# Four-bank rotation for the FFN down projection, and a new split of the final scaling between engines

A Trainium2 kernel in raw Bass, reviewed for correctness before it was run.

## The reference

~~~python
import math
import jax, jax.numpy as jnp
from jax import lax
import numpy as np
D_MODEL = 2048
BATCH = 1
SEQ = 512
DEPTH = 1
MEM_LEN = 256
N_HEADS_A = 8
N_KV_A = 2
HEAD_DIM_A = 128
ATTN_WIDTH = N_HEADS_A * HEAD_DIM_A
KV_WIDTH = N_KV_A * HEAD_DIM_A
IDX_HEADS = 16
IDX_DIM = 64
TOPK_MAX = 256
BLOCK_Q = 128
REL_BUCKETS = 32
REL_MAX_DIST = 128
SSM_WIDTH = D_MODEL // 4
SSM_GROUP = 16
SSM_GROUPS = SSM_WIDTH // SSM_GROUP
SSM_STATE = 64
X_HEADS = 4
X_HEAD_DIM = 128
X_WIDTH = X_HEADS * X_HEAD_DIM
D_FF = (11 * D_MODEL) // 4
CONV_WIDTH = 3
EPS = 1e-6
IN_SPLITS = (ATTN_WIDTH, KV_WIDTH, KV_WIDTH, IDX_HEADS * IDX_DIM, IDX_DIM, IDX_HEADS, SSM_WIDTH, D_MODEL, D_MODEL)
IN_COLS = sum(IN_SPLITS)
kernel_name = "hybrid_dsa_s5_gated_block"
def rms_norm(x, g):
    xf = x.astype(jnp.float32)
    y = xf * lax.rsqrt(jnp.mean(xf * xf, axis=-1, keepdims=True) + EPS)
    return (y * g.astype(jnp.float32)).astype(x.dtype)
def t5_bucket(n):
    n = jnp.maximum(n, 0)
    max_exact = REL_BUCKETS // 2
    nf = jnp.maximum(n, 1).astype(jnp.float32)
    large = max_exact + (jnp.log(nf / max_exact) / math.log(REL_MAX_DIST / max_exact)
                         * (REL_BUCKETS - max_exact)).astype(jnp.int32)
    large = jnp.minimum(large, REL_BUCKETS - 1)
    return jnp.where(n < max_exact, n, large)
def sparse_attention(q, k, v, qi, ki, wi, rel_bias):
    B, S = q.shape[0], q.shape[1]
    nb = S // BLOCK_Q
    k_sel = min(TOPK_MAX, S // 4)
    grp = N_HEADS_A // N_KV_A
    scale = HEAD_DIM_A ** -0.5
    neg = jnp.finfo(jnp.float32).min
    key_pos = jnp.arange(S, dtype=jnp.int32)
    def to_blocks(a):
        return jnp.moveaxis(a.reshape((B, nb, BLOCK_Q) + a.shape[2:]), 1, 0)
    starts = jnp.arange(nb, dtype=jnp.int32) * BLOCK_Q
    def one_block(args):
        qb, qib, wib, start = args
        q_pos = start + jnp.arange(BLOCK_Q, dtype=jnp.int32)
        causal = key_pos[None, :] <= q_pos[:, None]
        dots = jnp.einsum('bqhd,bsd->bqhs', qib, ki)
        idx_score = jnp.einsum('bqh,bqhs->bqs', wib, jax.nn.relu(dots)).astype(jnp.float32)
        idx_score = jnp.where(causal[None], idx_score, -jnp.inf)
        _, sel = lax.top_k(idx_score, k_sel)
        k_g = jax.vmap(lambda kk, ii: kk[ii])(k, sel)
        v_g = jax.vmap(lambda vv, ii: vv[ii])(v, sel)
        qg = qb.reshape(B, BLOCK_Q, N_KV_A, grp, HEAD_DIM_A)
        logits = jnp.einsum('bqhgd,bqnhd->bqhgn', qg, k_g).astype(jnp.float32) * scale
        dist = q_pos[None, :, None] - sel
        bias = rel_bias[t5_bucket(dist)].astype(jnp.float32)
        bias = bias.reshape(B, BLOCK_Q, k_sel, N_KV_A, grp).transpose(0, 1, 3, 4, 2)
        valid = (dist >= 0)[:, :, None, None, :]
        logits = jnp.where(valid, logits + bias, neg)
        p = jax.nn.softmax(logits, axis=-1).astype(v.dtype)
        out = jnp.einsum('bqhgn,bqnhd->bqhgd', p, v_g)
        return out.reshape(B, BLOCK_Q, ATTN_WIDTH)
    outs = lax.map(one_block, (to_blocks(q), to_blocks(qi), to_blocks(wi), starts))
    return jnp.moveaxis(outs, 0, 1).reshape(B, S, ATTN_WIDTH)
def s5_branch(u, lam_re, lam_im, log_dt, b_re, b_im, c_re, c_im, d_skip, w_glu, b_glu):
    B, S, _ = u.shape
    ug = u.reshape(B, S, SSM_GROUPS, SSM_GROUP).astype(jnp.float32)
    dt = jnp.exp(log_dt.astype(jnp.float32))[:, None]
    lr = lam_re.astype(jnp.float32)
    li = lam_im.astype(jnp.float32)
    mag = jnp.exp(lr * dt)
    ar = mag * jnp.cos(li * dt)
    ai = mag * jnp.sin(li * dt)
    den = lr * lr + li * li
    nr = ar - 1.0
    coef_r = (nr * lr + ai * li) / den
    coef_i = (ai * lr - nr * li) / den
    br = b_re.astype(jnp.float32)
    bi = b_im.astype(jnp.float32)
    bbar_re = coef_r[..., None] * br - coef_i[..., None] * bi
    bbar_im = coef_r[..., None] * bi + coef_i[..., None] * br
    bu_re = jnp.einsum('bsgc,gpc->bsgp', ug, bbar_re)
    bu_im = jnp.einsum('bsgc,gpc->bsgp', ug, bbar_im)
    a_re = jnp.broadcast_to(ar, bu_re.shape)
    a_im = jnp.broadcast_to(ai, bu_im.shape)
    def combine(left, right):
        a1r, a1i, b1r, b1i = left
        a2r, a2i, b2r, b2i = right
        return (a2r * a1r - a2i * a1i,
                a2r * a1i + a2i * a1r,
                a2r * b1r - a2i * b1i + b2r,
                a2r * b1i + a2i * b1r + b2i)
    _, _, xr, xi = lax.associative_scan(combine, (a_re, a_im, bu_re, bu_im), axis=1)
    y = (jnp.einsum('bsgp,gcp->bsgc', xr, c_re.astype(jnp.float32))
         - jnp.einsum('bsgp,gcp->bsgc', xi, c_im.astype(jnp.float32))
         + d_skip.astype(jnp.float32) * ug)
    y = y.reshape(B, S, SSM_WIDTH).astype(u.dtype)
    g = jax.nn.gelu(y)
    return g * jax.nn.sigmoid(g @ w_glu + b_glu)
def cross_attention(h, mem_n, wq, wkv, wo):
    B, S, _ = h.shape
    M = mem_n.shape[1]
    q = (h @ wq).reshape(B, S, X_HEADS, X_HEAD_DIM)
    k, v = jnp.split(mem_n @ wkv, 2, axis=-1)
    k = k.reshape(B, M, X_HEADS, X_HEAD_DIM)
    v = v.reshape(B, M, X_HEADS, X_HEAD_DIM)
    logits = jnp.einsum('bshd,bmhd->bhsm', q, k).astype(jnp.float32) * (X_HEAD_DIM ** -0.5)
    p = jax.nn.softmax(logits, axis=-1).astype(v.dtype)
    out = jnp.einsum('bhsm,bmhd->bshd', p, v).reshape(B, S, X_WIDTH)
    return out @ wo
def conv_ffn(u, w_up, conv_w, conv_b, w_down):
    hdn = u @ w_up
    c = hdn.shape[-1]
    hdn = lax.conv_general_dilated(hdn, conv_w[:, None, :].astype(hdn.dtype), window_strides=(1,),
                                   padding=[(CONV_WIDTH - 1, 0)],
                                   dimension_numbers=('NWC', 'WIO', 'NWC'),
                                   feature_group_count=c) + conv_b
    a, b = jnp.split(hdn, 2, axis=-1)
    return (jax.nn.silu(a) * b) @ w_down
def setup_inputs(seed: int = 0) -> dict:
    key = jax.random.key(seed)
    ks = jax.random.split(key, 32)
    L = DEPTH
    f32 = jnp.float32
    def nrm(k, shape, scale):
        return jax.random.normal(k, shape, f32) * scale
    def gain(k, shape):
        return 1.0 + 0.02 * jax.random.normal(k, shape, f32)
    lam_re = -0.5 + 0.01 * jax.random.normal(ks[5], (L, SSM_GROUPS, SSM_STATE), f32)
    lam_im = (math.pi * jnp.arange(SSM_STATE, dtype=f32))[None, None, :] \
        + 0.01 * jax.random.normal(ks[6], (L, SSM_GROUPS, SSM_STATE), f32)
    uu = jax.random.uniform(ks[7], (L, SSM_GROUPS), f32)
    log_dt = math.log(1e-3) + uu * (math.log(1e-1) - math.log(1e-3))
    return {
        'x': nrm(ks[0], (BATCH, SEQ, D_MODEL), 1.0),
        'mem': nrm(ks[1], (BATCH, MEM_LEN, D_MODEL), 1.0),
        'rel_bias': nrm(ks[2], (REL_BUCKETS, N_HEADS_A), 0.1),
        'norm_mix': gain(ks[3], (L, D_MODEL)),
        'w_in': nrm(ks[4], (L, D_MODEL, IN_COLS), D_MODEL ** -0.5),
        'ssm_lambda_re': lam_re,
        'ssm_lambda_im': lam_im,
        'ssm_log_dt': log_dt,
        'ssm_b_re': nrm(ks[8], (L, SSM_GROUPS, SSM_STATE, SSM_GROUP), (2 * SSM_GROUP) ** -0.5),
        'ssm_b_im': nrm(ks[9], (L, SSM_GROUPS, SSM_STATE, SSM_GROUP), (2 * SSM_GROUP) ** -0.5),
        'ssm_c_re': nrm(ks[10], (L, SSM_GROUPS, SSM_GROUP, SSM_STATE), (2 * SSM_STATE) ** -0.5),
        'ssm_c_im': nrm(ks[11], (L, SSM_GROUPS, SSM_GROUP, SSM_STATE), (2 * SSM_STATE) ** -0.5),
        'ssm_d': nrm(ks[12], (L, SSM_GROUPS, SSM_GROUP), 1.0),
        'ssm_w_glu': nrm(ks[13], (L, SSM_WIDTH, SSM_WIDTH), SSM_WIDTH ** -0.5),
        'ssm_b_glu': nrm(ks[14], (L, SSM_WIDTH), 0.02),
        'w_branch_a': nrm(ks[15], (L, ATTN_WIDTH, D_MODEL), ATTN_WIDTH ** -0.5),
        'w_branch_b': nrm(ks[16], (L, SSM_WIDTH, D_MODEL), SSM_WIDTH ** -0.5),
        'w_out': nrm(ks[17], (L, D_MODEL, D_MODEL), D_MODEL ** -0.5),
        'norm_cross': gain(ks[18], (L, D_MODEL)),
        'norm_mem': gain(ks[19], (L, D_MODEL)),
        'w_cross_q': nrm(ks[20], (L, D_MODEL, X_WIDTH), D_MODEL ** -0.5),
        'w_cross_kv': nrm(ks[21], (L, D_MODEL, 2 * X_WIDTH), D_MODEL ** -0.5),
        'w_cross_o': nrm(ks[22], (L, X_WIDTH, D_MODEL), X_WIDTH ** -0.5),
        'norm_ffn': gain(ks[23], (L, D_MODEL)),
        'w_up': nrm(ks[24], (L, D_MODEL, 2 * D_FF), D_MODEL ** -0.5),
        'ffn_conv_w': nrm(ks[25], (L, CONV_WIDTH, 2 * D_FF), CONV_WIDTH ** -0.5),
        'ffn_conv_b': nrm(ks[26], (L, 2 * D_FF), 0.02),
        'w_down': nrm(ks[27], (L, D_FF, D_MODEL), D_FF ** -0.5),
        'norm_final': gain(ks[28], (D_MODEL,)),
    }
def reference(x, mem, rel_bias, norm_mix, w_in, ssm_lambda_re, ssm_lambda_im, ssm_log_dt,
              ssm_b_re, ssm_b_im, ssm_c_re, ssm_c_im, ssm_d, ssm_w_glu, ssm_b_glu,
              w_branch_a, w_branch_b, w_out, norm_cross, norm_mem, w_cross_q, w_cross_kv,
              w_cross_o, norm_ffn, w_up, ffn_conv_w, ffn_conv_b, w_down, norm_final):
    B, S, _ = x.shape
    offsets = [int(o) for o in np.cumsum(IN_SPLITS)[:-1]]
    idx_w_scale = (IDX_HEADS * IDX_DIM) ** -0.5
    for l in range(DEPTH):
        u = rms_norm(x, norm_mix[l])
        q, k, v, qi, ki, wi, s_in, g_a, g_b = jnp.split(u @ w_in[l], offsets, axis=-1)
        y_a = sparse_attention(
            q.reshape(B, S, N_HEADS_A, HEAD_DIM_A),
            k.reshape(B, S, N_KV_A, HEAD_DIM_A),
            v.reshape(B, S, N_KV_A, HEAD_DIM_A),
            qi.reshape(B, S, IDX_HEADS, IDX_DIM), ki, wi * idx_w_scale, rel_bias)
        y_b = s5_branch(s_in, ssm_lambda_re[l], ssm_lambda_im[l], ssm_log_dt[l], ssm_b_re[l],
                        ssm_b_im[l], ssm_c_re[l], ssm_c_im[l], ssm_d[l], ssm_w_glu[l], ssm_b_glu[l])
        z = jax.nn.sigmoid(g_a) * (y_a @ w_branch_a[l]) + jax.nn.sigmoid(g_b) * (y_b @ w_branch_b[l])
        x = x + z @ w_out[l]
        x = x + cross_attention(rms_norm(x, norm_cross[l]), rms_norm(mem, norm_mem[l]),
                                w_cross_q[l], w_cross_kv[l], w_cross_o[l])
        x = x + conv_ffn(rms_norm(x, norm_ffn[l]), w_up[l], ffn_conv_w[l], ffn_conv_b[l], w_down[l])
    return rms_norm(x, norm_final)
_drawn_inputs = setup_inputs
def setup_inputs(seed=0):
    import zlib
    import numpy as np
    out = dict(_drawn_inputs(seed))
    spreads = {}
    factors = {'rel_bias': 6.751,
     'norm_mix': 4.491,
     'ssm_lambda_re': 64.0,
     'ssm_lambda_im': 36.664,
     'ssm_log_dt': 37.528,
     'ssm_b_re': 50.816,
     'ssm_b_im': 52.56,
     'ssm_c_re': 51.016,
     'ssm_c_im': 50.936,
     'ssm_b_glu': 8.0,
     'norm_cross': 8.0,
     'norm_mem': 8.0,
     'norm_ffn': 3.911,
     'ffn_conv_b': 4.023,
     'norm_final': 7.462}
    for name, (base, spread) in spreads.items():
        noise = np.random.default_rng([zlib.crc32(name.encode()), seed]).standard_normal(out[name].shape)
        drawn = base * np.exp(spread * noise) if base else spread * noise
        out[name] = __import__('jax').numpy.asarray(drawn.astype(out[name].dtype))
    for name, factor in factors.items():
        out[name] = (out[name] * factor).astype(out[name].dtype)
    return out
~~~

## The kernel before

This version passed the check below.

Parts that the change does not touch are left out, as marked.

~~~python
from contextlib import ExitStack, contextmanager
import numpy as np
import concourse.bass as bass
from concourse import mybir
F32 = mybir.dt.float32
F32R = mybir.dt.float32r
ALU = mybir.AluOpType
ACT = mybir.ActivationFunctionType
AX_X = mybir.AxisListType.X
P = 128
D = 2048
T = 512
KD = D // P
QT = T // P
M = 256
MT = M // P
HEADS, KVH, DH = 8, 2, 128
IH, ID = 16, 64
TOPK = min(256, T // 4)
BUCKETS = 32
SSM = D // 4
SB = SSM // P
GROUPS, GC, GP = 32, 16, 64
ST = GROUPS * GP // P
TPB = ST // SB
XH = 4
DFF = 11 * D // 4
FB = DFF // P
CH = 4
NCH = FB // CH
EPS = 1e-6
NEG = -1.0e30
LOWEST = -3.0e38
UT = 4
RING = 4
QS = float(DH) ** -0.5
WSCALE = float(IH * ID) ** -0.5
TWO_PI = 6.283185307179586
C1 = 6.28125
C2 = float(np.float32(TWO_PI - C1))
ROUND = 12582912.0
GELU_C = 2.0 * (2.0 / np.pi) ** 0.5
FLO = 32
FHI = T // FLO
KEYS = [P * (t + 1) for t in range(QT)]
OFF = [sum(KEYS[:t]) for t in range(QT)]
KOFF = [sum(T - P * j for j in range(t)) for t in range(QT)]
PAIRS = sum(KEYS)
PARAMS = [("g_mix", KD), ("g_cross", KD), ("g_mem", KD), ("g_ffn", KD), ("g_final", KD),
          ("ident", P), ("causal", P), ("lam_re", ST), ("lam_im", ST), ("log_dt", ST),
          ("b_glu", SB), ("d_skip", SB), ("conv_b", 2 * FB), ("conv_w", 2 * FB * 3)]
PCOL = {}
_at = 0
for _name, _n in PARAMS:
    PCOL[_name] = (_at, _n)
    _at += _n
NPARAM = _at
SPAN = T + P
PI_IN = 3.1415925
N_SPLIT_BEFORE_Q = 1 + 8 + KVH
N_SPLIT_BEFORE_B = N_SPLIT_BEFORE_Q + HEADS + SB
N_SPLIT_BEFORE_XQ = N_SPLIT_BEFORE_B + XH
UNITS_BEFORE_OUT = (1 + 8 + 2 * KVH + SB + HEADS) * (KD // UT) + KD * (KD // UT + 2) + KD * (KD // UT) + SB + KD
FIRST_POOL_CUT = (1 + 8) * (KD // UT) + 4
UNITS_D = KD // UT
N_UNITS = ((1 + 8 + 4 + 4 + 8) * UNITS_D + 16 * (UNITS_D + 2) + 16 * UNITS_D + SB + 16 + 16 * UNITS_D
           + 4 * UNITS_D + KD + 4 * UNITS_D + 16 + 2 * FB * UNITS_D + NCH * 16)
class Count:
    def __init__(self, const=0, terms=()):
        self.const, self.terms = const, tuple(terms)
    def plus(self, k):
        return Count(self.const + k, self.terms)
    def times(self, k):
        return Count(self.const * k, [(r, f * k) for r, f in self.terms])
    def value(self):
        v = self.const
        for register, factor in self.terms:
            v = register * factor + v
        return v
class Tally:
    def __init__(self, eng):
        self.eng, self.at = eng, {}
    def now(self, name):
        return self.at.setdefault(name, Count())
    def move(self, name, k=1):
        self.at[name] = self.now(name).plus(k)
    def value(self, name):
        return self.now(name).value()
    def next(self, name, k=1):
        self.move(name, k)
        return self.value(name)
    def due(self, name, k=1):
        self.move(name, k)
        c = self.now(name)
        assert c.const > 0 or not c.terms, name
        return c.const > 0
    def register(self, name):
        c = self.now(name)
        return self.eng.snap(self.eng.to_reg(c.value())) if c.terms else c.value()
    def add(self, name):
        self.move(name)
        return 1
    @contextmanager
    def loop(self, trips, **per):
        start = dict(self.at)
        with self.eng.Fori(0, trips) as i:
            for name, k in per.items():
                c = start.get(name, Count())
                self.at[name] = Count(c.const, c.terms + ((i, k),))
            yield i
            for name, c in self.at.items():
                moved = c.const - start.get(name, Count()).const
                assert moved == per.get(name, 0), (name, moved, per.get(name, 0))
        for name, k in per.items():
            self.at[name] = start.get(name, Count()).plus(k * trips)
def layer(nc, wstream, xt, memt, params, b_re, b_im, c_re, c_im, rel, onehot, strips, out):
    ctx = ExitStack()
    with ctx:
        def sb(name, shape, dt=F32, on=ctx):
            return on.enter_context(nc.sbuf_tensor(name, [P] + list(shape), dt))
# ... lines 121 to 184 left out
                cost, sint = sb("cost", [T], F32, f), sb("sint", [T], F32, f)
                wr, wi = sb("wr", [T], F32, f), sb("wi", [T], F32, f)
                zr, zi = sb("zr", [T], F32, f), sb("zi", [T], F32, f)
                rot = sb("rot", [T], F32, f)
                u_now = sb("u_now", [T], F32, f)
                bb_now = sb("bb_now", [2, P], F32, f)
                c_now = sb("c_now", [2, TPB, 2 * GC], F32, f)
        with ExitStack() as e:
            g_hi, g_lo = sb("g_hi", [SB, T], F32R, e), sb("g_lo", [SB, T], F32R, e)
            yb_hi, yb_lo = sb("yb_hi", [SB, T], F32R, e), sb("yb_lo", [SB, T], F32R, e)
        bank = [ctx.enter_context(nc.psum_tensor(f"bank{i}", [P, T], F32)) for i in range(8)]
        proj, pair, turn, attn = bank[0:2], bank[2:4], bank[4:7], bank[7]
        sems = {}
        for names in ("raw0 raw1 raw2 raw3 w_hi w_lo units_done proj_read",
                      "params_in x_again strip_out strip_in dup_in out_stored s5_in",
                      "act_hi_done act_lo_done ones_set square_done square_read sumsq_total inverse_done",
                      "root_done hi_done lo_done dve_step pool_step act_step wi_turned",
                      "dots_done relu_done dots_added bias_product bias_row v_turned v_hi_done v_lo_done",
                      "mask_done biasm_done logits_done logits_read shifted exp_done prob_done",
                      "turn_done pt_hi_done pt_lo_done attn_done attn_hi_done attn_lo_done",
                      "s5_scaled s5_exp s5_angles s5_sines s5_steps s5_tables s5_padded bb_turned bb_kept",
                      "bu_done states_done y_done slots_set gate_done gelu_in gelu_mid gelu_done",
                      "mem_hi_done mem_lo_done mem_summed mem_total conv_in conv_done silu_done h_ready",
                      "gained scaled_v scaled_p newton_done",
                      "y_kept c_set mixed gelu_out glu_done g_hi_done h_hi_done h_lo_done mem_in gate_b_done bu_read"):
            for n in names.split():
                sems[n] = ctx.enter_context(nc.semaphore(n))
        x_in = [ctx.enter_context(nc.semaphore(f"x_in{i}")) for i in range(8)]
# ... lines 213 to 218 left out
        block = ctx.enter_context(nc.Block())
        @block.sync
        def _(sp):
            sp.dma_start(par[:], params).then_inc(sems["params_in"], 16)
            w = Tally(sp)
            for s in range(RING):
                sp.dma_start(raw[:, s, :], wstream[s]).then_inc(sems[f"raw{s}"], 16)
            w.at["w_lo"] = Count(0)
            with w.loop(N_UNITS // RING - 1, w_lo=RING) as i:
                for s in range(RING):
                    sp.wait_ge(sems["w_lo"], w.next("w_lo"))
                    sp.dma_start(raw[:, s, :], wstream[(i + 1) * RING + s]).then_inc(sems[f"raw{s}"], 16)
            for m in range(0, KD, 2):
                sp.wait_ge(sems["scaled_v"], m // 2 + 1)
                sp.dma_start(out[:, m, :], res[:, m, :]).then_inc(sems["out_stored"], 16)
            sp.wait_ge(sems["out_stored"], 16 * KD)
        @block.tensor
        def _(pe):
            w = Tally(pe)
            w.at["proj_read"] = Count(-2)
            def three(out_, hi_w, lo_w, hi_a, lo_a, start, stop):
                nc.tensor.matmul(out_, hi_w, hi_a, start=start, stop=False)
                nc.tensor.matmul(out_, hi_w, lo_a, start=False, stop=False)
                return nc.tensor.matmul(out_, lo_w, hi_a, start=False, stop=stop)
            def unit(out_, hi, lo, q, last, first=None, ready=None):
                slot = w.now("unit").const % RING
                pe.wait_ge(sems["w_lo"], w.next("w_lo"))
                for kk in range(UT):
                    if ready:
                        pe.wait_ge(sems[ready], w.next(ready))
                    c = slice(kk * P, (kk + 1) * P)
                    ins = three(out_, whi[:, slot, c], wlo[:, slot, c], hi(q * UT + kk), lo(q * UT + kk),
                                (q == 0) and kk == 0, last and kk == UT - 1)
                ins.then_inc(sems["units_done"], w.add("units_done"))
                w.move("unit")
            def tiles(t):
                return lambda k: t[:, k, :]
            def project(hi, lo, units, cols=T, ready=None, between=()):
                out_ = proj[w.now("block").const % 2][:, 0:cols]
                if w.due("proj_read"):
                    pe.wait_ge(sems["proj_read"], w.value("proj_read"))
                for q in range(units):
                    unit(out_, tiles(hi), tiles(lo), q, q == units - 1, ready=ready)
                    if q < len(between) and between[q]:
                        between[q]()
                w.move("block")
            def total():
                pe.wait_ge(sems["square_read"], w.next("square_read", KD))
                nc.tensor.matmul(turn[0][:, :], ones[:, :], sumsq[:, :], start=True, stop=True).then_inc(
                    sems["sumsq_total"], w.add("sumsq_total"))
            pe.wait_ge(sems["ones_set"], 1)
            project(act_hi, act_lo, UNITS_D, ready="act_lo_done")
            total()
            project(act_hi, act_lo, UNITS_D)
# ... lines 273 to 286 left out
            pe.wait_ge(sems["bias_row"], 1)
            for dst, src in ((turn[1], bb_re), (turn[2], bb_im)):
                for jb in range(SB):
                    ins = nc.tensor.transpose(dst[:, jb * P:(jb + 1) * P], src[:, jb * P:(jb + 1) * P], ident)
                ins.then_inc(sems["bb_turned"], w.add("bb_turned"))
            pe.wait_ge(sems["dup_in"], 32)
# ... lines 293 to 302 left out
            def turn_v(j):
                pe.wait_ge(sems["proj_read"], w.now("staged").plus(1).value())
                slot = w.now("staged").const % 2
                pe.wait_ge(sems["bb_kept"], 2)
                for kt in range(QT):
# ... lines 308 to 311 left out
            project(act_hi, act_lo, UNITS_D)
            w.at["staged"] = w.now("block").plus(-1)
            project(act_hi, act_lo, UNITS_D, between=(None, lambda: turn_v(0)))
            w.at["staged"] = w.now("block").plus(-1)
            project(act_hi, act_lo, UNITS_D, between=(None, lambda: turn_v(1)))
            project(act_hi, act_lo, UNITS_D)
            def logits(h):
                pe.wait_ge(sems["lo_done"], w.next("lo_done:q"))
                for n, t in enumerate(range(QT - 1, -1, -1)):
                    if w.due("logits_read"):
                        pe.wait_ge(sems["logits_read"], w.value("logits_read"))
# ... lines 323 to 327 left out
            def turn_prob():
                pe.wait_ge(sems["prob_done"], w.next("prob_done"))
                if w.due("pt_lo_done:free", 3):
                    pe.wait_ge(sems["pt_lo_done"], w.value("pt_lo_done:free"))
                for b, kts in enumerate(((0,), (1,), (2, 3))):
                    at = 0
                    for kt in kts:
# ... lines 335 to 432 left out
            for k in range(KD):
                slot = w.now("unit").const % RING
                pe.wait_ge(sems["w_lo"], w.next("w_lo"))
                for t in range(MT):
# ... lines 437 to 439 left out
                ins.then_inc(sems["units_done"], w.add("units_done"))
                w.move("unit")
            def x_logits(h):
                pe.wait_ge(sems["lo_done"], w.next("lo_done:q"))
# ... lines 444 to 474 left out
            for h in range(XH):
                project(act_hi, act_lo, UNITS_D,
                        between=((lambda: x_logits(h - 1)) if h >= 1 else None,
                                 (lambda: x_weigh(h - 2)) if h >= 2 else None, None,
                                 x_turn if h >= 1 else None))
# ... lines 480 to 484 left out
            with w.loop(4, **four):
                for _ in range(4):
                    project(oc_hi, oc_lo, 1)
            def up():
                for _ in range(2):
                    project(act_hi, act_lo, UNITS_D)
            def down(part, last=False):
                hi, lo = h_hi[:, part * CH:(part + 1) * CH, :], h_lo[:, part * CH:(part + 1) * CH, :]
                w.move("h_lo_done", CH)
                count = w.register("h_lo_done")
                pe.wait_ge(sems["ones_set"], 1)
                pe.wait_ge(sems["h_lo_done"], count)
                with w.loop(4, **four):
                    for _ in range(4):
                        project(hi, lo, 1)
            w.at["act_lo_done"] = Count(3 * KD)
            project(act_hi, act_lo, UNITS_D, ready="act_lo_done")
            total()
            project(act_hi, act_lo, UNITS_D)
            pair_of = {k: 2 * v for k, v in dict(w_lo=UNITS_D, units_done=UNITS_D, unit=UNITS_D, block=1, proj_read=1).items()}
            with w.loop(3, **pair_of):
                up()
            n = 2 * CH * 2 * UNITS_D + 2 * 16
            with w.loop((NCH - 1) // 2, w_lo=n, units_done=n, unit=n, block=2 * (2 * CH + 16), proj_read=2 * (2 * CH + 16),
                        h_lo_done=2 * CH):
                for part in range(2):
                    up()
# ... lines 512 to 517 left out
        def _(dve):
            w = Tally(dve)
            def step(ins):
                ins.then_inc(sems["dve_step"], w.add("dve_step"))
                dve.wait_ge(sems["dve_step"], w.value("dve_step"))
            def mult(out_, a, b):
                return nc.vector.tensor_tensor(out_, a, b, ALU.mult)
            def minus(out_, a, b):
                return nc.vector.tensor_tensor(out_, a, b, ALU.subtract)
            def plus(out_, a, b):
                return nc.vector.tensor_tensor(out_, a, b, ALU.add)
            def cut(k=1):
                for _ in range(k):
                    slot = w.now("cut").const % RING
                    dve.wait_ge(sems["w_hi"], w.next("w_hi"))
                    minus(wlo[:, slot, :], raw[:, slot, :], whi[:, slot, :].bitcast(F32)).then_inc(
                        sems["w_lo"], w.add("w_lo"))
                    w.move("cut")
            def arrived(units):
                dve.wait_ge(sems["units_done"], w.next("units_done", units))
                b = w.now("block").const % 2
                w.move("block")
                return proj[b], b
            def scaled(units, extra=None, cols=slice(0, T), by=None):
                src, b = arrived(units)
                by = rstd[:, :] if by is None else by
                dst = stage[:, b, cols]
                if extra is None:
                    ins = mult(dst, src[:, cols], by)
                else:
                    ins = nc.vector.scalar_tensor_tensor(out=dst, in0=src[:, cols], scalar=extra, in1=by,
                                                         op0=ALU.mult, op1=ALU.mult)
                ins.then_inc(sems["proj_read"], w.add("proj_read"))
                return b
            def low(dst, b, cols=slice(0, T), rows=slice(0, P), hi=None):
                dve.wait_ge(sems["hi_done"], w.next("hi_done"))
                minus(dst, stage[rows, b, cols], hi.bitcast(F32)).then_inc(sems["lo_done"], w.add("lo_done"))
            def inverse_rms():
                dve.wait_ge(sems["sumsq_total"], w.next("sumsq_total"))
# ... lines 557 to 649 left out
            for dst, src in ((bbt_re, turn[1]), (bbt_im, turn[2])):
                dve.wait_ge(sems["bb_turned"], w.next("bb_turned"))
                nc.vector.tensor_copy(dst[:, :, :], src[:, :].rearrange("p (j s) -> p j s", j=SB)).then_inc(
                    sems["bb_kept"], w.add("bb_kept"))
            for t in range(QT - 1, 0, -1):
# ... lines 655 to 665 left out
            def apart_step(ins):
# ... lines 667 to 669 left out
                dve.wait_ge(sems["dve_step"], count)
            def rounds(src, last=False):
                for t in range(QT - 1, 0, -1):
                    a, n = OFF[t] - P, KEYS[t]
# ... lines 674 to 690 left out
            def s_block(j):
                src, _ = arrived(UNITS_D)
                mult(s_in[:, j, :], src[:, :], rstd[:, :]).then_inc(sems["proj_read"], w.add("proj_read"))
            assert TOPK // 8 == 16
            more(3)
# ... lines 696 to 747 left out
            def turned_low(parts):
                for b, (dst, hi, n) in enumerate(parts):
                    dve.wait_ge(sems["pt_hi_done"], w.next("pt_hi_done"))
                    minus(dst, turn[b][:, 0:n], hi.bitcast(F32)).then_inc(sems["pt_lo_done"], w.add("pt_lo_done"))
            def attn_low(dst, hi):
                dve.wait_ge(sems["attn_hi_done"], w.next("attn_hi_done"))
                minus(dst, attn[:, :], hi.bitcast(F32)).then_inc(sems["attn_lo_done"], w.add("attn_lo_done"))
            PROBS = [prob[:, OFF[t]:OFF[t] + KEYS[t]] for t in range(QT)]
            TURNED = [(pt_lo[:, a:b], pt_hi[:, a:b], b - a) for a, b in ((0, T), (T, KOFF[2]), (KOFF[2], PAIRS))]
            def query_block(lo, hi, units=UNITS_D):
                b = scaled(units, extra=QS)
                low(lo, b, hi=hi)
# ... lines 760 to 816 left out
            def gated(jb, jj, prev=None):
# ... lines 818 to 824 left out
                turn_back()
                src, _ = arrived(2)
                dve.wait_ge(sems["gate_done"], w.next("gate_done"))
                mult(res[:, bass.ds(tile, 1), :].squeeze(1), src[:, :], stage[:, b, :]).then_inc(
                    sems["proj_read"], w.add("proj_read"))
            w.at["y_done"] = Count(0)
# ... lines 831 to 867 left out
            for j in range(SB):
                src, b = arrived(1)
                nc.vector.tensor_scalar(stage[:, b, :], src[:, :], col("b_glu", j), None, ALU.add).then_inc(
                    sems["proj_read"], w.add("proj_read"))
                dve.wait_ge(sems["gate_done"], w.next("gate_done"))
                mult(stage[:, b, :], stage[:, b, :], s_in[:, j, :]).then_inc(sems["glu_done"], w.add("glu_done"))
                dve.wait_ge(sems["glu_done"], w.value("glu_done"))
                low(yb_lo[:, j, :], b, hi=yb_hi[:, j, :])
            dve.wait_ge(sems["lo_done"], w.value("lo_done"))
            with w.loop(4, units_done=8, block=2, proj_read=2, **{"gate_b_done:free": 2}):
# ... lines 878 to 880 left out
            with w.loop(4, units_done=4, block=4, proj_read=4, mixed=4, act_hi_done=4, act_lo_done=4) as i:
                for k in range(4):
                    m = i * 4 + k
                    src, b = arrived(1)
                    r = res[:, bass.ds(m, 1), :].squeeze(1)
                    mult(stage[:, b, :], src[:, :], sig_b[:, bass.ds(m, 1), :].squeeze(1)).then_inc(
                        sems["proj_read"], w.add("proj_read"))
                    dve.wait_ge(sems["proj_read"], w.value("proj_read"))
                    plus(r, r, stage[:, b, :]).then_inc(sems["mixed"], w.add("mixed"))
                    dve.wait_ge(sems["act_hi_done"], w.next("act_hi_done"))
                    minus(act_lo[:, bass.ds(m, 1), :].squeeze(1), r,
                          act_hi[:, bass.ds(m, 1), :].squeeze(1).bitcast(F32)).then_inc(
                              sems["act_lo_done"], w.add("act_lo_done"))
            def add_block(m, units):
                src, _ = arrived(units)
                r = res[:, bass.ds(m, 1), :].squeeze(1)
                plus(r, r, src[:, :]).then_inc(sems["proj_read"], w.add("proj_read"))
            w.at["cut"] = w.at["w_hi"] = w.at["w_lo"] = Count(UNITS_BEFORE_OUT + 4)
            dve.wait_ge(sems["w_lo"], w.value("w_lo"))
            step(nc.vector.memset(mem_acc[:, :], 0.0))
            def mem_low(m):
                r = mem_raw[:, bass.ds(m, 1), :].squeeze(1)
                dve.wait_ge(sems["mem_hi_done"], w.next("mem_hi_done"))
                nc.vector.scalar_tensor_tensor(
              out=mem_lo[:, bass.ds(m, 1), :].squeeze(1), in0=r, scalar=col("g_mem", m),
              in1=mem_hi[:, bass.ds(m, 1), :].squeeze(1).bitcast(F32), op0=ALU.mult, op1=ALU.subtract).then_inc(
                  sems["mem_lo_done"], w.add("mem_lo_done"))
                dve.wait_ge(sems["mem_lo_done"], w.value("mem_lo_done"))
# ... lines 909 to 911 left out
            dve.wait_ge(sems["x_again"], 64)
            add_block(0, UNITS_D)
            cut(4)
            add_block(1, UNITS_D)
            with w.loop(KD // 2 - 1, w_hi=8, w_lo=8, cut=8, units_done=8, block=2, proj_read=2, mem_hi_done=2, mem_lo_done=2,
                        dve_step=4) as i:
                for k in range(2):
                    mem_low(i * 2 + k)
                    cut(4)
                    add_block(i * 2 + (k + 2), UNITS_D)
            mem_low(KD - 2)
            mem_low(KD - 1)
# ... lines 924 to 935 left out
            MEMC = slice(0, M)
            def mem_key(h):
                b = scaled(UNITS_D, cols=MEMC, by=rmem[:, 0:M])
                low(kc_lo[:, h, :], b, cols=MEMC, hi=kc_hi[:, h, :])
            mem_key(0)
            for k in range(4, 8):
# ... lines 942 to 959 left out
            XPARTS = [xprob[:, t, :] for t in range(QT)]
            XTURNED = [(xpt_lo[:, b, :], xpt_hi[:, b, :], T) for b in range(MT)]
# ... lines 962 to 985 left out
            with w.loop(4, w_hi=4, w_lo=4, cut=4, units_done=4, block=4, proj_read=4, act_hi_done=4, act_lo_done=4) as i:
                for k in range(4):
                    cut()
                    m = i * 4 + k
                    add_block(m, 1)
                    dve.wait_ge(sems["proj_read"], w.value("proj_read"))
                    low_tile(m, "g_ffn")
            step(nc.vector.memset(padded[:, :, 0:2], 0.0))
            def up_block(p, which):
                src, b = arrived(UNITS_D)
                blk = p + FB * which
                mult(padded[:, which, 2:T + 2], src[:, :], rstd[:, :]).then_inc(sems["proj_read"], w.add("proj_read"))
                dve.wait_ge(sems["conv_in"], w.next("conv_in"))
                c = conv[:, which, :]
# ... lines 1000 to 1016 left out
            PAIR = dict(w_hi=8, w_lo=8, cut=8, units_done=8, block=2, proj_read=2, conv_in=2, dve_step=2, conv_done=2,
# ... lines 1018 to 1020 left out
                up(i + 1, i + 1)
            n = 16 * CH + 2 * 16
            with w.loop((NCH - 1) // 2, w_hi=n, w_lo=n, cut=n, units_done=n, block=4 * CH + 32, proj_read=4 * CH + 32,
                        conv_in=4 * CH, dve_step=4 * CH, conv_done=4 * CH, silu_done=2 * CH, h_ready=2 * CH,
                        h_hi_done=2 * CH, h_lo_done=2 * CH) as c:
                for part in range(2):
                    first = c * (2 * CH) + CH * (part + 1)
                    h0 = CH * (1 - part)
                    up(first, h0)
                    with w.loop(4, w_hi=4, w_lo=4, cut=4, units_done=4, block=4, proj_read=4) as i:
                        for k in range(4):
                            cut()
                            add_block(i * 4 + k, 1)
                    with w.loop(CH - 1, **PAIR) as i:
                        up(first + i + 1, i + (h0 + 1))
            with w.loop(3, w_hi=4, w_lo=4, cut=4, units_done=4, block=4, proj_read=4) as i:
                for k in range(4):
                    cut()
                    add_block(i * 4 + k, 1)
            for k in range(12, KD):
                add_block(k, 1)
            inverse_rms()
            nc.vector.memset(small[:, 0:1], 0.0).then_inc(sems["newton_done"], w.add("newton_done"))
            for m in range(0, KD, 2):
                nc.vector.scalar_tensor_tensor(out=res[:, m, :], in0=res[:, m, :], scalar=col("g_final", m),
                                               in1=rstd[:, :], op0=ALU.mult, op1=ALU.mult).then_inc(
                                                   sems["scaled_v"], w.add("scaled_v"))
        @block.scalar
        def _(act):
            w = Tally(act)
            w.at["square_read:free"] = Count(-2)
            def copy(out_, in_, scale=1.0):
                return nc.scalar.activation(out_, in_, ACT.Copy, scale=scale)
            def at(t, i):
                return t[:, bass.ds(i, 1), :].squeeze(1)
            def cut(k=1):
                for _ in range(k):
                    n = w.now("cut")
                    slot = n.const % RING
                    act.wait_ge(sems[f"raw{slot}"], n.times(16 // RING).plus(16 - 16 // RING * slot).value())
                    if n.const >= RING:
                        act.wait_ge(sems["units_done"], n.plus(1 - RING).value())
                    copy(whi[:, slot, :], raw[:, slot, :]).then_inc(sems["w_hi"], w.add("w_hi"))
                    w.move("cut")
            def high_tile(i, gain):
                act.wait_ge(sems["ones_set"], 1)
# ... lines 1067 to 1078 left out
            def staged():
                act.wait_ge(sems["proj_read"], w.next("proj_read"))
                b = w.now("block").const % 2
                w.move("block")
                return b
            def skip(k=1):
                w.move("proj_read", k)
                w.move("block", k)
            def high(dst, cols=slice(0, T), rows=slice(0, P)):
                b = staged()
                act.wait_ge(sems["ones_set"], 1)
                copy(dst, stage[rows, b, cols]).then_inc(sems["hi_done"], w.add("hi_done"))
            for i in range(8):
                act.dma_start(res[:, 2 * i:2 * i + 2, :], xt[:, 2 * i:2 * i + 2, :]).then_inc(x_in[i], 16)
            flat = "p (j c) -> p j c"
            for dst, src in ((s5t[:, 0, :], b_re), (s5t[:, 1, :], b_im), (cc_re[:, :, :].rearrange("p j c -> p (j c)"), c_re),
                             (cc_im[:, :, :].rearrange("p j c -> p (j c)"), c_im),
                             (rel_sb[0:BUCKETS, :], rel), (onehot_sb[0:BUCKETS, :], onehot)):
                act.dma_start(dst, src).then_inc(sems["s5_in"], 16)
            act.wait_ge(sems["params_in"], 16)
            act.wait_ge(sems["ones_set"], 1)
# ... lines 1100 to 1174 left out
            PROBS = [prob[:, OFF[t]:OFF[t] + KEYS[t]] for t in range(QT)]
            TURNED = [(pt_hi[:, a:b], b - a) for a, b in ((0, T), (T, KOFF[2]), (KOFF[2], PAIRS))]
# ... lines 1177 to 1285 left out
            MEMC = slice(0, M)
# ... lines 1287 to 1291 left out
            for h in range(1, XH):
                high(kc_hi[:, h, :], cols=MEMC)
                if h < 3:
                    for k in range(4 * (h + 1), 4 * (h + 2)):
# ... lines 1296 to 1302 left out
            XPARTS = [xprob[:, t, :] for t in range(QT)]
            XLOGITS = [pair[t // 2][:, (t % 2) * M:(t % 2 + 1) * M] for t in range(QT)]
            XTURNED = [(xpt_hi[:, b, :], T) for b in range(MT)]
# ... lines 1306 to 1344 left out
            PAIR = dict(w_hi=8, cut=8, proj_read=2, block=2, conv_in=2, conv_done=2, silu_done=1, h_ready=1, h_hi_done=1)
# ... lines 1346 to 1357 left out
                        skip(4)
                    with w.loop(CH - 1, **PAIR) as i:
                        up(first + i + 1, i + (h0 + 1))
            def last_block(m, k):
                staged()
                square(m, k)
            with w.loop(3, w_hi=4, cut=4, proj_read=4, block=4, square_done=4, **{"square_read:free": 4}) as i:
                for k in range(4):
                    cut()
                    last_block(i * 4 + k, k)
            for k in range(12, KD):
                last_block(k, k)
            for m in range(1, KD, 2):
                nc.scalar.activation(res[:, m, :], res[:, m, :], ACT.Copy, scale=col("g_final", m)).then_inc(
                    sems["gained"], w.add("gained"))
            root(rstd[:, :])
            for m in range(1, KD, 2):
                act.wait_ge(sems["scaled_p"], w.next("scaled_p"))
                act.dma_start(out[:, m, :], res[:, m, :]).then_inc(sems["out_stored"], 16)
        @block.gpsimd
        def _(pool):
            w = Tally(pool)
            def tt(out_, a, b, op):
                return nc.gpsimd.tensor_tensor(out_, a, b, op)
            def step(ins):
                ins.then_inc(sems["pool_step"], w.add("pool_step"))
                pool.wait_ge(sems["pool_step"], w.value("pool_step"))
            def cut(k=1):
                for _ in range(k):
                    slot = w.now("cut").const % RING
                    pool.wait_ge(sems["w_hi"], w.next("w_hi"))
                    tt(wlo[:, slot, :], raw[:, slot, :], whi[:, slot, :].bitcast(F32), ALU.subtract).then_inc(
                        sems["w_lo"], w.add("w_lo"))
                    w.move("cut")
            def add_squares():
                step(nc.gpsimd.memset(sumsq[:, :], 0.0))
# ... lines 1394 to 1426 left out
            def strip_load(h):
                src = bass.AP(tensor=strips.tensor, offset=h * P * (SPAN + 1) + P - 1, ap=[[SPAN, P], [1, T]])
                pool.dma_start(strip[:, :], src).then_inc(sems["strip_in"], 16)
            w.at["cut"] = w.at["w_hi"] = w.at["w_lo"] = Count(FIRST_POOL_CUT)
            pool.wait_ge(sems["w_lo"], w.value("w_lo"))
# ... lines 1432 to 1449 left out
                if i == 0:
                    pool.wait_ge(sems["mask_done"], w.next("mask_done"))
                bias_and_mask(i)
                if i + 1 < HEADS:
                    strip_load(i + 1)
                cut(2 if i else 0)
            with w.loop((UNITS_BEFORE_OUT + 4 - FIRST_POOL_CUT - 24 - HEADS * 4) // 4, w_hi=4, w_lo=4, cut=4):
                cut(4)
            for _ in range(3):
                pool.wait_ge(sems["sumsq_total"], w.next("sumsq_total"))
                add_squares()
            pool.wait_ge(sems["newton_done"], w.next("newton_done"))
            for m in range(1, KD, 2):
                pool.wait_ge(sems["gained"], w.next("gained"))
                tt(res[:, m, :], res[:, m, :], rstd[:, :], ALU.mult).then_inc(sems["scaled_p"], w.add("scaled_p"))
def t5_buckets():
    n = np.maximum(T - 1 - np.arange(SPAN), 0)
    exact = BUCKETS // 2
    nf = np.maximum(n, 1).astype(np.float32)
    large = exact + (np.log(nf / np.float32(exact)) / np.float32(np.log(128 / exact))
                     * np.float32(BUCKETS - exact)).astype(np.int32)
    return np.where(n < exact, n, np.minimum(large, BUCKETS - 1))
def units(wt):
    k, m = wt.shape
    return wt.reshape(k // T, UT, P, m // P, P).transpose(3, 0, 2, 1, 4).reshape(m // P, k // T, P, T)
def columns(v):
    return np.asarray(v).reshape(-1, P).T
def weight_stream(w_in, w_glu, w_a, w_b, w_out, w_q, w_kv, w_o, w_up, w_down):
# ... lines 1478 to 1481 left out
    q, k, v, qi, ki, wi, s, ga, gb = np.split(w_in, cuts[:-1], axis=1)
    put(units(np.concatenate([ki, wi, np.zeros((D, P - ID - IH), np.float32)], axis=1)))
    for m in (qi, k, v):
        put(units(m))
    s = units(s)
    put(s[2:4])
    put(units(q))
    put(s[0:2])
    ga, a, gb, b = units(ga), units(w_a), units(gb), units(w_b)
    for m in range(KD):
        put(ga[m])
        put(a[m])
    put(gb[0:8])
    put(units(w_glu))
    put(gb[8:16])
    put(b)
    put(units(w_out))
    put(units(w_kv[:, :XH * P]))
    put(w_kv[:, XH * P:])
    put(units(w_q))
    put(units(w_o))
    up, down = units(w_up), w_down
    for c in range(NCH + 1):
        for p in range(CH):
# ... lines 1506 to 1508 left out
            if p == 0 and c > 0:
                put(units(down[(c - 1) * CH * P:c * CH * P]))
    return np.concatenate(parts, axis=0)
def kernel(**inputs):
# ... lines 1513 to 1548 left out
    args = [nc.dram_tensor(n, v.shape, mybir.dt.from_np(v.dtype), kind="ExternalInput").ap() for n, v in arrays.items()]
    strips = nc.dram_tensor("strips", (HEADS, P, SPAN + 1), F32, kind="Internal").ap()
    out = nc.dram_tensor("out", (P, KD, T), F32, kind="ExternalOutput").ap()
# ... lines 1552 to 1555 left out
~~~

## The change

The FFN down projection produces short one-unit blocks, so the change lets TensorE run four blocks ahead of VectorE instead of two. It rotates the outputs over the two idle `pair` banks and the two `proj` banks, and relaxes the `proj_read` wait by two while the down loop runs. The final norm's output tiles are re-divided, eleven to VectorE (`V_TILES`) and five to the ScalarE and GpSimd path (`P_TILES`), because VectorE handles a tile faster.

~~~diff
--- before.py
+++ after.py
@@ -61,8 +61,10 @@
 N_SPLIT_BEFORE_B = N_SPLIT_BEFORE_Q + HEADS + SB
 N_SPLIT_BEFORE_XQ = N_SPLIT_BEFORE_B + XH
 UNITS_BEFORE_OUT = (1 + 8 + 2 * KVH + SB + HEADS) * (KD // UT) + KD * (KD // UT + 2) + KD * (KD // UT) + SB + KD
 FIRST_POOL_CUT = (1 + 8) * (KD // UT) + 4
+P_TILES = [m for m in range(KD) if m % 3 == 1]
+V_TILES = [m for m in range(KD) if m % 3 != 1]
 UNITS_D = KD // UT
 N_UNITS = ((1 + 8 + 4 + 4 + 8) * UNITS_D + 16 * (UNITS_D + 2) + 16 * UNITS_D + SB + 16 + 16 * UNITS_D
            + 4 * UNITS_D + KD + 4 * UNITS_D + 16 + 2 * FB * UNITS_D + NCH * 16)
 class Count:
@@ -193,8 +195,9 @@
             g_hi, g_lo = sb("g_hi", [SB, T], F32R, e), sb("g_lo", [SB, T], F32R, e)
             yb_hi, yb_lo = sb("yb_hi", [SB, T], F32R, e), sb("yb_lo", [SB, T], F32R, e)
         bank = [ctx.enter_context(nc.psum_tensor(f"bank{i}", [P, T], F32)) for i in range(8)]
         proj, pair, turn, attn = bank[0:2], bank[2:4], bank[4:7], bank[7]
+        down_bank = [bank[2], bank[3], bank[1], bank[0]]
         sems = {}
         for names in ("raw0 raw1 raw2 raw3 w_hi w_lo units_done proj_read",
                       "params_in x_again strip_out strip_in dup_in out_stored s5_in",
                       "act_hi_done act_lo_done ones_set square_done square_read sumsq_total inverse_done",
@@ -227,10 +230,10 @@
             with w.loop(N_UNITS // RING - 1, w_lo=RING) as i:
                 for s in range(RING):
                     sp.wait_ge(sems["w_lo"], w.next("w_lo"))
                     sp.dma_start(raw[:, s, :], wstream[(i + 1) * RING + s]).then_inc(sems[f"raw{s}"], 16)
-            for m in range(0, KD, 2):
-                sp.wait_ge(sems["scaled_v"], m // 2 + 1)
+            for n, m in enumerate(V_TILES):
+                sp.wait_ge(sems["scaled_v"], n + 1)
                 sp.dma_start(out[:, m, :], res[:, m, :]).then_inc(sems["out_stored"], 16)
             sp.wait_ge(sems["out_stored"], 16 * KD)
         @block.tensor
         def _(pe):
@@ -252,10 +255,10 @@
                 ins.then_inc(sems["units_done"], w.add("units_done"))
                 w.move("unit")
             def tiles(t):
                 return lambda k: t[:, k, :]
-            def project(hi, lo, units, cols=T, ready=None, between=()):
-                out_ = proj[w.now("block").const % 2][:, 0:cols]
+            def project(hi, lo, units, cols=T, ready=None, between=(), to=None):
+                out_ = (to or proj[w.now("block").const % 2])[:, 0:cols]
                 if w.due("proj_read"):
                     pe.wait_ge(sems["proj_read"], w.value("proj_read"))
                 for q in range(units):
                     unit(out_, tiles(hi), tiles(lo), q, q == units - 1, ready=ready)
@@ -493,11 +496,13 @@
                 w.move("h_lo_done", CH)
                 count = w.register("h_lo_done")
                 pe.wait_ge(sems["ones_set"], 1)
                 pe.wait_ge(sems["h_lo_done"], count)
+                w.move("proj_read", -2)
                 with w.loop(4, **four):
-                    for _ in range(4):
-                        project(hi, lo, 1)
+                    for k in range(4):
+                        project(hi, lo, 1, to=down_bank[k])
+                w.move("proj_read", 2)
             w.at["act_lo_done"] = Count(3 * KD)
             project(act_hi, act_lo, UNITS_D, ready="act_lo_done")
             total()
             project(act_hi, act_lo, UNITS_D)
@@ -890,10 +895,11 @@
                     dve.wait_ge(sems["act_hi_done"], w.next("act_hi_done"))
                     minus(act_lo[:, bass.ds(m, 1), :].squeeze(1), r,
                           act_hi[:, bass.ds(m, 1), :].squeeze(1).bitcast(F32)).then_inc(
                               sems["act_lo_done"], w.add("act_lo_done"))
-            def add_block(m, units):
+            def add_block(m, units, at=None):
                 src, _ = arrived(units)
+                src = at or src
                 r = res[:, bass.ds(m, 1), :].squeeze(1)
                 plus(r, r, src[:, :]).then_inc(sems["proj_read"], w.add("proj_read"))
             w.at["cut"] = w.at["w_hi"] = w.at["w_lo"] = Count(UNITS_BEFORE_OUT + 4)
             dve.wait_ge(sems["w_lo"], w.value("w_lo"))
@@ -1029,20 +1035,20 @@
                     up(first, h0)
                     with w.loop(4, w_hi=4, w_lo=4, cut=4, units_done=4, block=4, proj_read=4) as i:
                         for k in range(4):
                             cut()
-                            add_block(i * 4 + k, 1)
+                            add_block(i * 4 + k, 1, down_bank[k])
                     with w.loop(CH - 1, **PAIR) as i:
                         up(first + i + 1, i + (h0 + 1))
             with w.loop(3, w_hi=4, w_lo=4, cut=4, units_done=4, block=4, proj_read=4) as i:
                 for k in range(4):
                     cut()
-                    add_block(i * 4 + k, 1)
+                    add_block(i * 4 + k, 1, down_bank[k])
             for k in range(12, KD):
-                add_block(k, 1)
+                add_block(k, 1, down_bank[k % 4])
             inverse_rms()
             nc.vector.memset(small[:, 0:1], 0.0).then_inc(sems["newton_done"], w.add("newton_done"))
-            for m in range(0, KD, 2):
+            for m in V_TILES:
                 nc.vector.scalar_tensor_tensor(out=res[:, m, :], in0=res[:, m, :], scalar=col("g_final", m),
                                                in1=rstd[:, :], op0=ALU.mult, op1=ALU.mult).then_inc(
                                                    sems["scaled_v"], w.add("scaled_v"))
         @block.scalar
@@ -1366,13 +1372,13 @@
                     cut()
                     last_block(i * 4 + k, k)
             for k in range(12, KD):
                 last_block(k, k)
-            for m in range(1, KD, 2):
+            for m in P_TILES:
                 nc.scalar.activation(res[:, m, :], res[:, m, :], ACT.Copy, scale=col("g_final", m)).then_inc(
                     sems["gained"], w.add("gained"))
             root(rstd[:, :])
-            for m in range(1, KD, 2):
+            for m in P_TILES:
                 act.wait_ge(sems["scaled_p"], w.next("scaled_p"))
                 act.dma_start(out[:, m, :], res[:, m, :]).then_inc(sems["out_stored"], 16)
         @block.gpsimd
         def _(pool):
@@ -1458,9 +1464,9 @@
             for _ in range(3):
                 pool.wait_ge(sems["sumsq_total"], w.next("sumsq_total"))
                 add_squares()
             pool.wait_ge(sems["newton_done"], w.next("newton_done"))
-            for m in range(1, KD, 2):
+            for m in P_TILES:
                 pool.wait_ge(sems["gained"], w.next("gained"))
                 tt(res[:, m, :], res[:, m, :], rstd[:, :], ALU.mult).then_inc(sems["scaled_p"], w.add("scaled_p"))
 def t5_buckets():
     n = np.maximum(T - 1 - np.arange(SPAN), 0)
~~~

## The check

The check is the build for the chip, then a run in the instruction-level simulator with its race detector on. The run must end, and the outputs must be finite and agree with the reference within bounds. The ways it can end:

A. it passes
B. a data race: two accesses to the same memory (SBUF, PSUM or DRAM) that nothing orders, a PSUM bank conflict among them
C. a semaphore race: a wait that different increments can meet, or an increment or clear that is not ordered with a wait and can change what the wait sees
D. deadlock or hang: instructions wait on each other for ever, whether the build finds the cycle, the simulator stops, or the run times out
E. NaN or inf turns up in an output or on the way
F. wrong values: finite, but they differ from the reference by more than the check allows
G. a read of memory that was never written or still holds another tile's data, or an access out of bounds
H. the build refuses the kernel: no space, an operand or instruction that the hardware rules do not allow, or a check of the builder such as low-precision accumulation
I. the chip stops the program with an error

## The review, before the run

**Bank reuse inside `down` (highest risk).** `proj_read` starts at `Count(-2)`, so block B normally waits for B-2 reads. `w.move("proj_read", -2)` makes that B-4 inside the loop. Call the down blocks n to n+15, with banks 2, 3, 1, 0 repeating. Block n+4 writes bank 2 and waits for n reads, which is exactly the read of block n. The other three banks work out the same way.

**Entry to `down`.** The two up blocks just before it, n-2 and n-1, may still be unread, because `h_lo_done` covers only the previous chunk. Block n+2 writes bank 1 and waits for the read of n-2. Block n+3 writes bank 0 and waits for n-1. This is safe only if n-2 sits in bank 1, so the number of blocks before the FFN must be odd.

- Input projections: 1+8+2+2+2+8+2 = 25.
- Gate A with branch A: 32. Gate B: 16. GLU: 4. Branch B: 16. `w_out`: 16. The running total is 109.
- Cross keys 4, cross queries 4, `w_o` 16, which gives 133.
- The memory-value loop moves `unit` and no `block` in the visible lines.

133 is odd, so each up pair goes to bank 1 and then bank 0, which is the order in `down_bank`. Each later part adds 8+16 = 24 blocks, so the parity holds over all five trips and both parts. With even parity this would be a race, so this is the place that deserves the least trust.

**Exit from `down`.** `w.move("proj_read", 2)` restores the lag. Block n+16 is an up block in bank 1 and waits for n+14, the last user of bank 1. Block n+17 is in bank 0 and waits for n+15. Safe.

**Banks 2 and 3 against earlier users.** Cross-attention logits used `pair`. The first down waits on `h_lo_done`, which VectorE raises long after those reads, and ScalarE's reads come before it through the probability chain. Between two downs, the last uses of banks 2 and 3 are n'+12 and n'+13. The next down starts at n'+24 and waits for n'+20. `total()` writes `turn[0]`, bank 4, so it does not meet them.

**Reader agreement.** VectorE takes `down_bank[k]` in the trip loop and in the last three-trip loop, and `down_bank[k % 4]` for 12..15, matching the `k` order on TensorE. It still calls `arrived`, so `block` and `units_done` advance as before. The `w_o` calls keep the default bank on both engines. `to or ...` and `at or src` act on tensor handles, which should be truthy.

**Tally checks.** The -2 precedes the loop's snapshot and the +2 follows it. The inner loop still moves 4, and the outer loop's net movement is unchanged. The constant stays far above zero, so the assertion in `due` holds.

**h buffers and weight ring.** Reuse of `h_hi` and `h_lo` depends on VectorE having waited for `units_done` of the earlier down. The ring depends on `units_done` and `w_lo`. Neither relied on the shorter lag, and the relaxed wait adds no cycle.

**Accumulation.** Each one-unit block owns its bank and starts with `start` at kk = 0. No two open groups share a bank.

**Final scaling.** `P_TILES` is 1, 4, 7, 10, 13, and `V_TILES` has the other eleven. VectorE raises `scaled_v` eleven times in the order in which sync waits `n + 1`. `gained` and `scaled_p` each count five on both sides. Stores total sixteen, so `16 * KD` is met. VectorE overwrites `res` only after `sumsq_total`, which follows every ScalarE square. ScalarE scales its tiles in place after its own squares. GpSimd waits for `newton_done` and `gained`. The arithmetic per tile is unchanged.

Chances: A 0.90, B 0.04, C 0.01, D 0.01, E 0.005, F 0.015, G 0.005, H 0.01, I 0.005.

Forecast: A

## The result

The version passed the check.

## An earlier try

An earlier version of this change failed with a data race:

~~~text
PsumBankConflict: PSUM bank conflict (core 0): PE WRITE(bank0) and the earlier DVE READ(bank0) both use PSUM bank 0, partitions 0-31, and nothing orders them: the earlier instruction is DVE instruction #1324 and engine PE is only synchronized with DVE instructions through #1322. Two engines may not access one 2048-byte PSUM bank within the same 32-partition quadrant at the same time, reads included and whether or not their bytes overlap (here partitions 0-127 on DVE and 0-127 on PE): the bank is one single-ported RAM per partition and the hardware does not arbitrate. On trn2 the NEFF runs to completion and NRT reports TRAINIUM_NC_ERROR_TYPE_PSUM_COLLISION (NRT_EXEC_COMPLETED_WITH_ERR, code 1004), a colliding read can return corrupted data and a colliding Activation or DVE write is mostly dropped; measured for every pairing of a PE write, an Activation read or write and a DVE read or write in one block, clean across quadrants and across banks. Order the two with a semaphore wait, or put them on different banks. (neuron-cc's scheduler fences such pairs, in a pass concourse does not run; Tile serializes the accesses to each PSUM bank.)
[cut]
~~~

From that version to this one:

~~~diff
--- before.py
+++ after.py
@@ -190,19 +190,19 @@
                 rot = sb("rot", [T], F32, f)
                 u_now = sb("u_now", [T], F32, f)
                 bb_now = sb("bb_now", [2, P], F32, f)
                 c_now = sb("c_now", [2, TPB, 2 * GC], F32, f)
         with ExitStack() as e:
             g_hi, g_lo = sb("g_hi", [SB, T], F32R, e), sb("g_lo", [SB, T], F32R, e)
             yb_hi, yb_lo = sb("yb_hi", [SB, T], F32R, e), sb("yb_lo", [SB, T], F32R, e)
         bank = [ctx.enter_context(nc.psum_tensor(f"bank{i}", [P, T], F32)) for i in range(8)]
         proj, pair, turn, attn = bank[0:2], bank[2:4], bank[4:7], bank[7]
-        down_bank = bank[2:4] + bank[0:2]
+        down_bank = [bank[2], bank[3], bank[1], bank[0]]
         sems = {}
         for names in ("raw0 raw1 raw2 raw3 w_hi w_lo units_done proj_read",
                       "params_in x_again strip_out strip_in dup_in out_stored s5_in",
                       "act_hi_done act_lo_done ones_set square_done square_read sumsq_total inverse_done",
                       "root_done hi_done lo_done dve_step pool_step act_step wi_turned",
                       "dots_done relu_done dots_added bias_product bias_row v_turned v_hi_done v_lo_done",
                       "mask_done biasm_done logits_done logits_read shifted exp_done prob_done",
                       "turn_done pt_hi_done pt_lo_done attn_done attn_hi_done attn_lo_done",
                       "s5_scaled s5_exp s5_angles s5_sines s5_steps s5_tables s5_padded bb_turned bb_kept",
~~~

## Which parts matter

Each of these was run through the same check:

- the change without its part at lines 256 to 499 (from `def project(hi, lo, units, cols=T, ready=None, between=()):`) of the kernel before: gave wrong values ("output 0 (1, 512, 2048): relative error 1.401e+00 (under 2e-2 is asked for); farthest at (0, 149, 1183): -34.994232177734375 for 24.116796493530273")

## Why

The change depends on the bank order in `down_bank`. The earlier try differed from this version, as shown, only in that list, and it failed with a PSUM bank conflict.

**Entry to `down`.** `w.move("proj_read", -2)` turns "wait for the read two blocks back" into "four blocks back". Call the down blocks n to n+15. The up pair before them, n-2 and n-1, sits in the `proj` banks chosen by `w.now("block").const % 2`.

Block n+2 waits only for the read of n-2, and n+3 for the read of n-1. Each must therefore write the bank whose reader it waits for.

The parity follows from the block counts. There are 133 blocks before the FFN. Then come two projections, three `up()` pairs and one more pair, which makes n = 143 for the first down. So n-2 = 141 is in bank 1 and n-1 = 142 is in bank 0. Each further part adds 2 + 16 + 6 = 24 blocks, so the parity stays the same on every trip.

`down_bank = [bank[2], bank[3], bank[1], bank[0]]` matches: n+2 goes to bank 1 and n+3 to bank 0.

**What the earlier try shows.** With `bank[2:4] + bank[0:2]`, n+2 wrote bank 0 after waiting for n-2, while the last reader of bank 0 was n-1. That is one VectorE read too few. The tool named a pair of this kind: a PE write to bank 0 against an earlier DVE read of bank 0 that PE had not waited for. With the opposite parity the entry would have been ordered, so the failure agrees with the odd count. The instruction numbers in the message are not traced to a block here.

**Exit from `down`.** `w.move("proj_read", 2)` restores the lag of two. Up block n+16 is in bank 1 and waits for n+14, which used bank 1. Block n+17 is in bank 0 and waits for n+15, which used bank 0. The earlier order would have been wrong here as well, since n+15 would have held bank 1. The message does not reach that place.

**Inside and between downs.** Four banks at a lag of four give block n+4 the bank of block n, and it waits for that block's read. Inside the outer loop the next down begins 24 blocks later and waits for n+20, past the last uses of banks 2 and 3 at n+12 and n+13. The last down follows only three up pairs, so it begins 22 blocks after the one before it and waits for n+18, which is also past them; 22 is even, so the parity holds there too.

**Writer and reader agree.** TensorE passes `to=down_bank[k]` and VectorE passes `down_bank[k]` or `down_bank[k % 4]`. The run without the part at lines 256 to 499 left TensorE on the two `proj` banks. The output was finite but wrong, with relative error 1.401.

By the same count, VectorE then read the right bank only for k = 2 and 3. For k = 0 and 1 it read banks 2 and 3, which the down blocks no longer wrote. That no race was reported there also fits the odd parity.

**Tally.** The -2 lies before the inner loop takes its snapshot and the +2 lies after it. The assertion `moved == per.get(name, 0)` still sees four per inner trip and an unchanged total per outer trip. Leaving out the +2 would have failed that assertion in the outer loop (not run).

**Final scaling.** `V_TILES` has eleven tiles and `P_TILES` has five. Sync waits for `scaled_v` as `n + 1`, in the order VectorE raises it. `gained` and `scaled_p` are each raised and awaited five times, and sixteen stores satisfy `16 * KD`. Keeping the old `m // 2 + 1` over `V_TILES` would have made the waits disagree with the tile order (not run).

**Not settled.** No run isolates the final-scaling split or the relaxed lag. The reuse of `h_hi` and `h_lo` rests partly on lines left out and on the passing run.

## On a chip

The simulator pass does not show that the longer lag or the new tile split saves time on a chip. The Trainium skill's SBUF page says a VectorE instruction with two SBUF inputs contends with a GpSimd instruction that reads SBUF, and the second to issue blocks fully, so the scaling tail may overlap less than planned. No chip run is shown.

## The review in hindsight

The forecast was right. The deciding step was to work out the entry to `down` with numbers: "This is safe only if n-2 sits in bank 1, so the number of blocks before the FFN must be odd", followed by the sum to 133 and the check that each part adds 24.

The earlier try confirms that this was the place to look. Its bank list had the last two entries swapped, and the run failed on bank 0, the bank that the same counting singles out. The review also checked the exit, where the old order would have raced a second time.

It did not carry the count to the first down block itself, n = 143. The blocks in between number ten, an even count, so the conclusion stands. Its "The next down starts at n'+24" does not hold for the last down, which starts 22 blocks after the one before it; that count is even too, and the wait still covers banks 2 and 3. The claim that the h buffers did not rely on the shorter lag was stated without a quoted line, and the run without a fault agrees with it.

## What to carry to other kernels

When a rotation over more banks is spliced into an older rotation and both share one read counter, check the blocks at the seams. Each write must wait for the read of the block that last held that same bank, not merely for enough reads. Count the blocks before the seam, take the parity, and repeat the check at entry, at exit and after a full trip. Change the writer's and the reader's bank choice together: the run that lacked the writer's side gave finite, wrong values.
